# A change to a kernel

A Trainium2 kernel in Tile. Each change is traced through the code before it is run; then its result is given, and at the end why.

## The inputs

From the reference program:

~~~python
D_MODEL = 2048
BATCH = 1
SEQ = 256
DEPTH = 1
SB_HEADS = 8
SB_HEAD_DIM = 128
SB_WIDTH = SB_HEADS * SB_HEAD_DIM
Q_BLOCK = 128
S5_WIDTH = 1024
S5_GROUP = 16
S5_GROUPS = S5_WIDTH // S5_GROUP
S5_STATE = 64
ML_HEADS = 4
ML_HEAD_DIM = 256
ML_WIDTH = ML_HEADS * ML_HEAD_DIM
ML_CHUNK = 64
ML_CONV = 4
N_GROUPS = 4
EXPERTS_PER_GROUP = 8
N_EXPERTS = N_GROUPS * EXPERTS_PER_GROUP
TOP_K = 2
EXPERT_FF = 256
EPS = 1e-6
IN_SIZES = (SB_WIDTH, SB_WIDTH, SB_WIDTH,
            S5_WIDTH,
            ML_WIDTH, ML_WIDTH, ML_WIDTH, ML_WIDTH,
            ML_HEADS, ML_HEADS,
            D_MODEL, D_MODEL, D_MODEL)
IN_COLS = sum(IN_SIZES)
kernel_name = "hybrid_sb_s5_mlstm_hmoe_adaln"
~~~

The reference program's inputs, by name, type and shape:

~~~text
x: float32 [1, 256, 2048]
c: float32 [1, 2048]
norm_mix_g: float32 [1, 2048]
norm_moe_g: float32 [1, 2048]
final_g: float32 [2048]
w_ada: float32 [1, 2048, 12288]
b_ada: float32 [1, 12288]
w_in: float32 [1, 2048, 14344]
ml_conv: float32 [1, 4, 2048]
ml_i_bias: float32 [1, 4]
ml_f_bias: float32 [1, 4]
s5_lam_re: float32 [1, 64, 64]
s5_lam_im: float32 [1, 64, 64]
s5_log_dt: float32 [1, 64]
s5_b_re: float32 [1, 64, 64, 16]
s5_b_im: float32 [1, 64, 64, 16]
s5_c_re: float32 [1, 64, 16, 64]
s5_c_im: float32 [1, 64, 16, 64]
s5_d: float32 [1, 1024]
s5_w_glu: float32 [1, 1024, 1024]
p_sb: float32 [1, 1024, 2048]
p_s5: float32 [1, 1024, 2048]
p_ml: float32 [1, 1024, 2048]
w_out: float32 [1, 2048, 2048]
moe_w_group: float32 [1, 2048, 4]
moe_b_group: float32 [1, 4]
moe_w_router: float32 [1, 2048, 32]
moe_b_router: float32 [1, 32]
moe_w1: float32 [1, 32, 2048, 256]
moe_w3: float32 [1, 32, 2048, 256]
moe_w2: float32 [1, 32, 256, 2048]
~~~

## The kernel

This version passes the check below. Parts that the changes do not touch are left out, as marked.

~~~python
import math
from contextlib import ExitStack
import numpy as np
import concourse.bass as bass
import concourse.tile as tile
from concourse import mybir
from concourse._compat import with_exitstack
F32 = mybir.dt.float32
F32R = mybir.dt.float32r
I32 = mybir.dt.int32
AF = mybir.ActivationFunctionType
ALU = mybir.AluOpType
AX = mybir.AxisListType
PSUM = bass.MemoryType.PSUM
P = 128
D = 2048
T = 256
W = 1024
NE = 32
FF = 256
# ... lines 21 to 36 left out
def kernel_body(ctx: ExitStack, tc: tile.TileContext, A, out, dbg=None):
# ... lines 38 to 44 left out
    def psum(tag, name):
        return ps.tile([P, 512], F32, tag=tag, name=name)
# ... lines 47 to 73 left out
    hT = [cp.tile([P, 16, T], F32R, tag=f"H{i}", name=f"hT{i}") for i in range(2)]
    def load_raw(src_ap, shape, name, rp=None, bufs=None):
        raw = (rp or st).tile([P, 2048], F32, tag="raw", bufs=bufs, name=name)
# ... lines 77 to 86 left out
    def split(src, shape, name):
        hi = st.tile([P, 1024], F32R, tag="hi", name=name + "h")
        lo = st.tile([P, 1024], F32R, tag="lo", name=name + "l")
        names = "abc"[:len(shape)]
        kw = {names[i]: shape[i] for i in range(len(shape))}
        hv, lv = hi, lo
        if len(shape) > 1:
            pat = f"p ({' '.join(names)}) -> p {' '.join(names)}"
            hv, lv = hi.rearrange(pat, **kw), lo.rearrange(pat, **kw)
        nc.scalar.copy(out=hv, in_=src)
        nc.vector.tensor_tensor(out=lv, in0=src, in1=hv.bitcast(F32), op=ALU.subtract)
        return hv, lv
    def wsplit(src_ap, name):
        raw = load_raw(src_ap, (4, 512), name)
        parts = [split(raw[:, 2 * h:2 * h + 2, :], (2, 512), f"{name}_{h}") for h in range(2)]
        return lambda kk: (parts[kk // 2][0][:, kk % 2], parts[kk // 2][1][:, kk % 2])
    def mm3(o, lhs, rhs, start, stop, **kw):
        nc.tensor.matmul(o, lhsT=lhs[0], rhs=rhs[0], start=start, stop=False, **kw)
        nc.tensor.matmul(o, lhsT=lhs[0], rhs=rhs[1], start=False, stop=False, **kw)
        nc.tensor.matmul(o, lhsT=lhs[1], rhs=rhs[0], start=False, stop=stop, **kw)
# ... lines 107 to 110 left out
    class ChanChunk:
        def __init__(self, name, src, nk, mov, tag, evac):
            self.name, self.src, self.nj, self.mov, self.tag, self.evac = name, src, nk // 4, mov, tag, evac
        def step(self, j):
# ... lines 115 to 118 left out
            for kk in range(4):
                wh, wl = w(kk)
# ... lines 121 to 133 left out
    class TokChunk:
        def __init__(self, name, src, nk, mov, tag, evac):
            self.name, self.src, self.nj, self.mov, self.tag, self.evac = name, src, nk // 4, mov, tag, evac
        def run(self):
            b = [psum(self.tag, f"{self.name}_b{i}") for i in range(2)]
            for j in range(self.nj):
                w = wsplit(self.src(j), f"{self.name}_w{j}")
                for kk in range(4):
                    wh, wl = w(kk)
# ... lines 143 to 154 left out
    def transpose(o, i, n):
        nc.tensor.transpose(o, i, ident[:n, :n])
    def scoped(name, **kw):
        es = ExitStack()
        return es, es.enter_context(tc.tile_pool(name=name, bufs=1, reuse_waits="tile", **kw))
# ... lines 160 to 163 left out
    modc = cp.tile([P, 6, 16], F32, name="modc")
    G1 = cp.tile([P, 16], F32, name="G1")
    def ada_cols(v, acc, ncols, kcols):
        pt = psum("ms", f"adac{v}_{kcols}")
        n = ncols // 128
        for q in range(n):
            blk, kk = divmod(q, 4)
# ... lines 171 to 174 left out
    def ada_first(v, j):
        acc = pbp.tile([P, 1024], F32, tag="acc", bufs=1, name=f"acc{v}_{j}")
        a = acc[:, :512]
        for jr in range(4):
            raw = load_raw(A["w_ada"][512 * jr:512 * jr + 512, v * D + 512 * j:v * D + 512 * j + 512]
# ... lines 180 to 187 left out
    def ada_rest():
        for v in (2, 3, 4, 5):
            for half in range(2):
                acc = pbp.tile([P, 1024], F32, tag="acc", bufs=1, name=f"accr{v}_{half}")
                for jr in range(4):
                    for kp in range(2):
                        c0 = v * D + 1024 * half
                        raw = load_raw(A["w_ada"][512 * jr:512 * jr + 512, c0:c0 + 1024]
# ... lines 196 to 211 left out
        for tt in range(2):
            junk = st.tile([P, D], F32, tag="raw", name=f"junk{tt}")
            nc.scalar.activation(junk, x_sb[:, tt, :], AF.Square, accum_out=ss[:, tt:tt + 1])
        nc.scalar.activation(rstd, ss, AF.Sqrt, bias=eps_t, scale=1.0 / D)
        nc.vector.reciprocal(rstd, rstd)
        for tt in range(2):
            nc.vector.tensor_scalar(x_sb[:, tt, :], x_sb[:, tt, :], rstd[:, tt:tt + 1], None, op0=ALU.mult)
    def hT_block(j):
        sl = slice(4 * j, 4 * j + 4)
# ... lines 221 to 223 left out
        for kp in range(2):
            pt = psum("ms", f"xT{j}_{kp}").rearrange("p (k t) -> p k t", k=2)
            for q in range(2):
                kk = 2 * kp + q
# ... lines 228 to 230 left out
            for q in range(2):
                kk = 2 * kp + q
                k = 4 * j + kk
                nc.scalar.activation(h[:, kk, :], pt[:, q, :], AF.Identity, bias=modc[:, 0, k:k + 1],
                                     scale=G1[:, k:k + 1])
        nc.scalar.copy(out=hT[0][:, sl, :], in_=h)
# ... lines 237 to 239 left out
    def s5_params():
# ... lines 241 to 254 left out
        V = nc.vector
        xr, xi = t32(), t32()
        V.tensor_tensor(out=v2(xr), in0=v2(lre), in1=dtb, op=ALU.mult)
        V.tensor_tensor(out=v2(xi), in0=v2(lim), in1=dtb, op=ALU.mult)
# ... lines 259 to 276 left out
        V.tensor_tensor(out=cm1, in0=sh, in1=sh, op=ALU.mult)
# ... lines 278 to 284 left out
        V.tensor_tensor(out=em, in0=em, in1=xc, op=ALU.mult)
        V.tensor_tensor(out=mk, in0=xc, in1=xr, op=ALU.is_equal)
        V.tensor_scalar(em2, er, 1.0, None, op0=ALU.subtract)
        V.tensor_tensor(out=em, in0=em, in1=em2, op=ALU.subtract)
        V.tensor_tensor(out=em, in0=em, in1=mk, op=ALU.mult)
        V.tensor_tensor(out=em, in0=em, in1=em2, op=ALU.add)
        nr, ni, lr = t32(), t32(), t32()
        V.tensor_tensor(out=nr, in0=em, in1=cm1, op=ALU.mult)
        V.tensor_tensor(out=nr, in0=nr, in1=em, op=ALU.add)
        V.tensor_tensor(out=nr, in0=nr, in1=cm1, op=ALU.add)
        V.tensor_tensor(out=ni, in0=er, in1=sn, op=ALU.mult)
        V.tensor_scalar(lr, cm1, 1.0, None, op0=ALU.add)
        V.tensor_tensor(out=lr, in0=lr, in1=er, op=ALU.mult)
        dn, t1, cr, ci = t32(), t32(), t32(), t32()
        V.tensor_tensor(out=dn, in0=lre, in1=lre, op=ALU.mult)
        V.tensor_tensor(out=t1, in0=lim, in1=lim, op=ALU.mult)
        V.tensor_tensor(out=dn, in0=dn, in1=t1, op=ALU.add)
        V.reciprocal(dn, dn)
        V.tensor_tensor(out=cr, in0=nr, in1=lre, op=ALU.mult)
        V.tensor_tensor(out=t1, in0=ni, in1=lim, op=ALU.mult)
        V.tensor_tensor(out=cr, in0=cr, in1=t1, op=ALU.add)
        V.tensor_tensor(out=cr, in0=cr, in1=dn, op=ALU.mult)
        V.tensor_tensor(out=ci, in0=ni, in1=lre, op=ALU.mult)
        V.tensor_tensor(out=t1, in0=nr, in1=lim, op=ALU.mult)
        V.tensor_tensor(out=ci, in0=ci, in1=t1, op=ALU.subtract)
        V.tensor_tensor(out=ci, in0=ci, in1=dn, op=ALU.mult)
        pt = psum("ms", "s5c")
# ... lines 312 to 319 left out
        V.tensor_copy(out=LI, in_=pt[:, 32:64])
        V.tensor_scalar(LIn, pt[:, 32:64], -1.0, None, op0=ALU.mult)
        V.tensor_copy(out=cf, in_=pt[:, 64:128].rearrange("p (r j) -> p r j", r=2))
# ... lines 323 to 352 left out
        for r, nm in enumerate(("s5_c_re", "s5_c_im")):
# ... lines 354 to 358 left out
            for u4 in range(2):
# ... lines 360 to 362 left out
                nc.scalar.copy(out=CT[:, 4 * u4:4 * u4 + 4, r, :], in_=pt)
# ... lines 364 to 367 left out
        pt = psum("ms", "stgT")
        transpose(pt[:, :72], stg, 72)
        tapd = cp.tile([P, 72], F32, name="tapd")
        V.tensor_copy(out=tapd, in_=pt[:, :72])
        s5["tap"] = tapd[:, :64].rearrange("p (w c) -> p w c", w=4)
        s5["d"] = tapd[:, 64:72]
    def ev_copy(dst, c0, scale=None):
        def f(i, b):
            o = dst[:, c0 + 2 * i:c0 + 2 * i + 2, :]
            if scale is None:
                nc.scalar.copy(out=o, in_=b)
            else:
                nc.scalar.activation(o, b, AF.Copy, scale=scale)
        return f
    def ev_conv(dst, c0, q0):
        def f(i, b):
            for m in range(2):
# ... lines 385 to 389 left out
                for s in range(1, 4):
                    nc.vector.scalar_tensor_tensor(o[:, s:], b[:, m, :T - s], tap[:, 3 - s, col:col + 1],
                                                   o[:, s:], op0=ALU.mult, op1=ALU.add)
            o2 = dst[:, 2 * i:2 * i + 2, :]
            nc.scalar.activation(o2, o2, AF.Silu)
        return f
    def ev_tok(dst):
        def f(tt, b):
            nc.scalar.copy(out=dst[:, tt, :], in_=b)
        return f
    TB = 128
    def s5_run():
# ... lines 402 to 405 left out
        V = nc.vector
        for tb in range(T // TB):
# ... lines 408 to 410 left out
            for r in range(2):
                for u4 in range(2):
                    bank = [psum("ms", f"bub{tb}_{r}_{u4}_{q}").rearrange("p (u t) -> p u t", u=4)
                            for q in range(4)]
                    for uu in range(4):
                        ut = 4 * u4 + uu
                        for q in range(4):
                            sl = slice(32 * q, 32 * q + 32)
                            nc.tensor.matmul(bank[q][:, uu, :], lhsT=BT[sl, ut, r, :],
                                             rhs=u_sb[sl, ut, t0:t0 + TB], start=True, stop=True)
                    for q in range(4):
                        nc.scalar.copy(out=buv[:, r, 4 * u4:4 * u4 + 4, q, :], in_=bank[q])
                    yield
            for t in range(TB):
                cur = bu[:, :, :, t]
# ... lines 426 to 434 left out
                V.tensor_tensor(out=pp, in0=pp, in1=qq, op=ALU.add)
                V.tensor_tensor(out=cur, in0=cur, in1=pp, op=ALU.add)
# ... lines 437 to 440 left out
            for u4 in range(2):
                pt = psum("ms", f"yc{tb}_{u4}").rearrange("p (u t) -> p u t", u=4)
                for uu in range(4):
                    ut = 4 * u4 + uu
                    for q in range(4):
                        sl = slice(32 * q, 32 * q + 32)
# ... lines 447 to 449 left out
                for uu in range(4):
                    ut = 4 * u4 + uu
                    o = u_sb[:, ut, t0:t0 + TB]
                    V.scalar_tensor_tensor(o, o, s5["d"][:, ut:ut + 1], pt[:, uu, :], op0=ALU.mult, op1=ALU.add)
# ... lines 454 to 457 left out
        nc.scalar.copy(out=ygs[0], in_=yg)
        V.tensor_tensor(out=ygs[1], in0=yg, in1=ygs[0].bitcast(F32), op=ALU.subtract)
        s5["ygs"] = ygs
        yield
    def glu_chunk(c4, ysp):
        def ev(i, b):
            sg = pbp.tile([P, 2, T], F32, tag="sgb", bufs=2, name=f"glu{c4}_{i}")
# ... lines 465 to 467 left out
            nc.scalar.copy(out=ysp[0][:, c:c + 2, :], in_=sg)
            nc.vector.tensor_tensor(out=ysp[1][:, c:c + 2, :], in0=sg, in1=ysp[0][:, c:c + 2, :].bitcast(F32),
                                    op=ALU.subtract)
        ChanChunk(f"glu{c4}", rows_kp(A["s5_w_glu"], 512 * c4), 8, s5["ygs"], "mm", ev).run()
    ml = {}
    p1 = None
    def gates_chunk():
# ... lines 475 to 479 left out
        wh = p1.tile([P, 16, 8], F32R, name="wifh")
        wl = p1.tile([P, 16, 8], F32R, name="wifl")
        nc.scalar.copy(out=wh, in_=wif)
        nc.vector.tensor_tensor(out=wl, in0=wif, in1=wh.bitcast(F32), op=ALU.subtract)
# ... lines 484 to 486 left out
        pt = psum("ms", "gif")
        for k in range(16):
            mm3(pt[:8, :T], (wh[:, k, :], wl[:, k, :]), (hT[0][:, k, :], hT[1][:, k, :]), k == 0, k == 15)
        g8 = p1.tile([8, T], F32, name="g8")
        nc.scalar.activation(g8, pt[:8, :T], AF.Identity, bias=bias8)
# ... lines 492 to 494 left out
        V = nc.vector
        e4 = p1.tile([4, T], F32, name="e4")
        nc.scalar.activation(e4, f4, AF.Abs)
        nc.scalar.activation(e4, e4, AF.Exp, scale=-1.0)
        nc.scalar.activation(e4, e4, AF.Ln, bias=ones[:4, 0:1])
        V.scalar_tensor_tensor(f4, f4, 0.0, e4, op0=ALU.min, op1=ALU.subtract)
        on4 = cp.tile([4, T], F32, name="on4")
        nc.gpsimd.memset(on4, 1.0)
        V.tensor_tensor_scan(e4, on4, f4, 0.0, op0=ALU.mult, op1=ALU.add)
        F4 = e4
        a4 = i4
        V.tensor_tensor(out=a4, in0=i4, in1=F4, op=ALU.subtract)
        M4 = p1.tile([4, T], F32, name="M4")
        V.tensor_tensor_scan(M4, on4, a4, 0.0, op0=ALU.mult, op1=ALU.max)
        em4 = F4
        V.tensor_tensor(out=em4, in0=F4, in1=M4, op=ALU.add)
        nc.scalar.activation(em4, em4, AF.Exp, scale=-1.0)
        pa = psum("ms", "aT")
# ... lines 513 to 515 left out
        V.tensor_copy(out=acol, in_=pa[:, :8].rearrange("p (s h) -> p s h", s=2))
        ml["M4"], ml["em4"], ml["acol"] = M4, em4, acol
    SEG = ((0, 0, 256), (256, 128, 256))
    def mlstm_den(den_ps, h, hh, S):
        for s in range(2):
            o, t0, t1 = SEG[s]
            nc.tensor.matmul(den_ps[:4, t0:t1], lhsT=colsel[:, h, :], rhs=S[:, o:o + t1 - t0],
                             start=(hh == 0 and s == 0), stop=(hh == 1 and s == 1), skip_group_check=True)
    def mlstm_scores(qt, kt, h, hh):
        V = nc.vector
        pm = psum("ms", f"Mb{h}")
        nc.tensor.matmul(pm[:, :T], lhsT=sel4[:, h, :], rhs=ml["M4"], start=True, stop=True)
        E = p1.tile([P, 384], F32, tag="E", bufs=2, name=f"mlE{h}")
        for s in range(2):
            o, t0, t1 = SEG[s]
            V.tensor_scalar(E[:, o:o + t1 - t0], pm[:, t0:t1], ml["acol"][:, s, h:h + 1], 0.0,
                            op0=ALU.subtract, op1=ALU.max)
        nc.scalar.activation(E, E, AF.Exp, scale=-1.0)
        for o in (0, 256):
            V.tensor_tensor(out=E[:, o:o + 128], in0=E[:, o:o + 128], in1=le, op=ALU.mult)
        pk = psum("ms", f"kq{h}")
        for s in range(2):
            o, t0, t1 = SEG[s]
            for d in range(2):
                nc.tensor.matmul(pk[:, o:o + t1 - t0], lhsT=kt[:, 2 * hh + d, 128 * s:128 * s + 128],
                                 rhs=qt[:, 2 * hh + d, t0:t1], start=(d == 0), stop=(d == 1))
        S = p1.tile([P, 384], F32, tag="mlS", bufs=2, name=f"mlS{h}")
        V.scalar_tensor_tensor(S, pk[:, :384], 256.0 ** -0.5, E, op0=ALU.mult, op1=ALU.mult)
        return S
    def mlstm_out(h, hh, S, v_sb, o_sb, rec4, yd):
        V = nc.vector
        pn = psum("ms", f"num{h}").rearrange("p (v t) -> p v t", v=2)
        for vt in range(2):
            c0 = 256 * hh + 128 * vt
# ... lines 550 to 553 left out
        pr = psum("ms", f"rb{h}")
        nc.tensor.matmul(pr[:, :T], lhsT=sel4[:, h, :], rhs=rec4, start=True, stop=True)
        y = p1.tile([P, 2, T], F32, tag="mly", name=f"mly{h}")
        for vt in range(2):
            V.tensor_tensor(out=y[:, vt, :], in0=o_sb[:, 2 * hh + vt, :], in1=pr[:, :T], op=ALU.mult)
        V.tensor_tensor(out=y, in0=y, in1=pn, op=ALU.mult)
        nc.gpsimd.dma_start(out=yd[:, 2 * h:2 * h + 2, :], in_=y)
    def mlstm_rec(den_ps):
        V = nc.vector
        r4 = p1.tile([4, T], F32, tag="f4", name="r4")
        nc.scalar.activation(r4, den_ps[:4, :T], AF.Abs)
        V.tensor_tensor(out=r4, in0=r4, in1=ml["em4"], op=ALU.max)
        V.reciprocal(r4, r4)
        return r4
    def sb_head(h, hh, qt, kt, v_sb, yd):
        V = nc.vector
        pz = psum("ms", f"z{h}")
        for s in range(2):
            o, t0, t1 = SEG[s]
            nc.tensor.matmul(pz[:, o:o + t1 - t0], lhsT=kt[:, hh, 128 * s:128 * s + 128], rhs=qt[:, hh, t0:t1],
                             start=True, stop=True)
        z = pz[:, :384]
        l = p1.tile([P, 384], F32, tag="E", bufs=2, name=f"sbl{h}")
        nc.scalar.activation(l, z, AF.Abs)
        nc.scalar.activation(l, l, AF.Exp, scale=-1.0)
        nc.scalar.activation(l, l, AF.Ln, bias=ones[:, 0:1])
        sp = p1.tile([P, 384], F32, tag="sbs", bufs=2, name=f"sbs{h}")
        V.scalar_tensor_tensor(sp, z, 0.0, l, op0=ALU.max, op1=ALU.add)
        V.scalar_tensor_tensor(l, z, 0.0, l, op0=ALU.min, op1=ALU.subtract)
        for o in (0, 256):
            V.tensor_tensor(out=sp[:, o:o + 128], in0=sp[:, o:o + 128], in1=lt, op=ALU.mult)
        pr = psum("ms", f"rest{h}")
# ... lines 586 to 588 left out
        V.tensor_tensor(out=l, in0=l, in1=pr[:, :384], op=ALU.subtract)
# ... lines 590 to 592 left out
        py = psum("ms", f"sy{h}")
        for s in range(2):
            o, t0, t1 = SEG[s]
            nc.tensor.matmul(py[:, t0:t1], lhsT=v_sb[:, s, 128 * hh:128 * hh + 128], rhs=l[:, o:o + t1 - t0],
                             start=(s == 0), stop=(s == 1))
        y = p1.tile([P, T], F32, tag="sby", bufs=2, name=f"sby{h}")
        nc.scalar.copy(out=y, in_=py[:, :T])
# ... lines 600 to 607 left out
    early = [ChanChunk(f"u{i}", rows4(w_in, COL["u"] + 512 * i), 16, hT, "mm", ev_copy(u_sb, 4 * i))
# ... lines 609 to 618 left out
    for _ in s5g:
# ... lines 620 to 646 left out
    for i in range(2):
        mq, mk = qk_tile("mlq", i), qk_tile("mlk", i)
        for nm, t in (("mlq", mq), ("mlk", mk)):
            ChanChunk(f"{nm}{i}", rows4(w_in, COL[nm] + 512 * i), 16, hT, "mm",
                      ev_conv(t, 4 * i, 8 * (nm == "mlk"))).run()
        SS = [mlstm_scores(mq, mk, 2 * i + hh, hh) for hh in range(2)]
        mv = p1.tile([P, 2, 512], F32, tag=f"v{i}", name=f"mlv{i}")
        TokChunk(f"mlv{i}", rows4(w_in, COL["mlv"] + 512 * i), 16, hT, "mm", ev_tok(mv)).run()
        den = psum("ms", f"den{i}")
        for hh in range(2):
            mlstm_den(den, 2 * i + hh, hh, SS[hh])
        rec4 = mlstm_rec(den)
        mo = p1.tile([P, 4, T], F32, tag=f"o{i}", name=f"mlo{i}")
        ChanChunk(f"mlo{i}", rows4(w_in, COL["mlo"] + 512 * i), 16, hT, "mm", ev_sig(mo)).run()
        for hh in range(2):
            mlstm_out(2 * i + hh, hh, SS[hh], mv, mo, rec4, ymld)
    for i in range(2):
        sq, sk = qk_tile("sbq", i), qk_tile("sbk", i)
        for nm, t, sc in (("sbq", sq, 128.0 ** -0.5), ("sbk", sk, None)):
            ChanChunk(f"{nm}{i}", rows4(w_in, COL[nm] + 512 * i), 16, hT, "mm", ev_copy(t, 0, sc)).run()
        sv = p1.tile([P, 2, 512], F32, tag=f"v{i}", name=f"sbv{i}")
        TokChunk(f"sbv{i}", rows4(w_in, COL["sbv"] + 512 * i), 16, hT, "mm", ev_tok(sv)).run()
        for hh in range(4):
            todo.append(lambda h=4 * i + hh, hh=hh, sq=sq, sk=sk, sv=sv: sb_head(h, hh, sq, sk, sv, ysbd))
# ... lines 671 to 677 left out
    def ytiles(nm):
        return [pz["p"].tile([P, 8, T], F32R, tag=f"Y{i}", bufs=2, name=f"{nm}{i}") for i in range(2)]
    def yload(nm, yd):
        y = ytiles(nm)
        raw = load_raw(yd, (8, T), nm + "r")
        nc.scalar.copy(out=y[0], in_=raw)
        nc.vector.tensor_tensor(out=y[1], in0=raw, in1=y[0].bitcast(F32), op=ALU.subtract)
        return y
    def branch(bi, g, pmat, mk, late):
        ysp = None if late else mk()
        for c4 in range(4):
            sgs = []
            def ev_g(i, b, c4=c4, sgs=sgs):
                sg = pbp.tile([P, 2, T], F32, tag="sgb", bufs=2, name=f"sg{g}{c4}{i}")
                nc.scalar.activation(sg, b, AF.Sigmoid)
                sgs.append(sg)
            def ev_p(i, b, c4=c4, sgs=sgs):
# ... lines 695 to 699 left out
                else:
                    nc.vector.tensor_tensor(out=sg, in0=sg, in1=b, op=ALU.mult)
                    nc.vector.tensor_tensor(out=mt, in0=mt, in1=sg, op=ALU.add)
            ChanChunk(f"{g}{c4}", rows4(w_in, COL[g] + 512 * c4), 16, hT, "mm", ev_g).run()
            if ysp is None:
# ... lines 705 to 708 left out
            ChanChunk(f"p{g}{c4}", rows_kp(A[pmat], 512 * c4), 8, ysp, "mm", ev_p).run()
    branch(0, "g_ml", "p_ml", lambda: yload("yml", ymld), True)
    branch(1, "g_sb", "p_sb", lambda: yload("ysb", ysbd), False)
    for _ in s5r:
# ... lines 713 to 720 left out
    for _ in adag:
# ... lines 722 to 725 left out
    for c4 in range(4):
        sl = slice(4 * c4, 4 * c4 + 4)
        nc.scalar.copy(out=mh[0][:, sl, :], in_=mT[:, sl, :])
        nc.vector.tensor_tensor(out=mh[1][:, sl, :], in0=mT[:, sl, :], in1=mh[0][:, sl, :].bitcast(F32),
                                op=ALU.subtract)
# ... lines 731 to 733 left out
    V = nc.vector
    pd = pool("pd", bufs=1, reuse_waits="tile")
    x1 = pd.tile([P, 2, D], F32, name="x1")
    nc.sync.dma_start(out=x1, in_=A["x"].rearrange("(t p) d -> p t d", p=P))
    grow = dr.tile([2, D], F32, name="grow")
    def gate_row(i, v):
        nc.gpsimd.dma_start(out=grow[i].rearrange("(j q k) -> q j k", q=P, k=4),
                            in_=modc[:, v, :].rearrange("p (j k) -> p j k", k=4))
        dst = pd.tile([P, D], F32, tag="gb", name=f"gb{v}")
        nc.gpsimd.dma_start(out=dst, in_=grow[i].rearrange("(o c) -> o c", o=1).to_broadcast([P, D]))
        return dst
    gb1 = gate_row(0, 2)
    wr = pd.tile([P, 16, 36], F32, name="wr")
    for nm, n, o in (("moe_w_group", 4, 0), ("moe_w_router", 32, 4)):
        wt = pd.tile([P, 4, 4 * n], F32, tag="jk", bufs=2, name=f"{nm}_t")
        nc.gpsimd.dma_start(out=wt, in_=A[nm].rearrange("(j p k) c -> p j (k c)", p=P, k=4))
        nc.gpsimd.tensor_copy(out=wr[:, :, o:o + n], in_=wt.rearrange("p j (k c) -> p (j k) c", k=4))
    rb = pd.tile([1, 36], F32, name="rb")
    nc.gpsimd.dma_start(out=rb[:, 0:4], in_=A["moe_b_group"].rearrange("(o c) -> o c", o=1))
    nc.gpsimd.dma_start(out=rb[:, 4:36], in_=A["moe_b_router"].rearrange("(o c) -> o c", o=1))
    G2 = cp.tile([P, 16], F32, name="G2")
    V.scalar_tensor_tensor(G2, modc[:, 4, :], 1.0, gmoe.rearrange("p j k -> p (j k)"), op0=ALU.add, op1=ALU.mult)
    wg = pd.tile([P, 16, 36], F32, name="wg")
    V.tensor_tensor(out=wg, in0=wr, in1=G2[:, :, None].to_broadcast([P, 16, 36]), op=ALU.mult)
    ssp = cp.tile([P, 2, 4], F32, name="ssp")
    L2 = pd.tile([P, 36], F32, name="L2")
    def shift_logits():
        pt = psum("ms", "l2r")
        for k in range(16):
            nc.tensor.matmul(pt[:1, :36], lhsT=modc[:, 3, k:k + 1], rhs=wr[:, k, :], start=(k == 0), stop=(k == 15))
        row = pd.tile([1, 36], F32, name="l2row")
        V.tensor_tensor(out=row, in0=pt[:1, :36], in1=rb, op=ALU.add)
        pt = psum("ms", "l2b")
        nc.tensor.matmul(pt[:, :36], lhsT=ones[0:1, :], rhs=row, start=True, stop=True)
        V.tensor_copy(out=L2, in_=pt[:, :36])
    L1 = pd.tile([P, 2, 36], F32, name="L1")
    def ev_out(c4):
        def f(tt, b):
            sl = slice(512 * c4, 512 * c4 + 512)
            tmp = pd.tile([P, 512], F32, tag="jk", bufs=2, name=f"ot{c4}{tt}")
            V.tensor_tensor(out=tmp, in0=b, in1=gb1[:, sl], op=ALU.mult)
            V.tensor_tensor(out=x1[:, tt, sl], in0=x1[:, tt, sl], in1=tmp, op=ALU.add)
            sq = pd.tile([P, 512], F32, tag="sq", name=f"sq1_{c4}{tt}")
            nc.scalar.activation(sq, x1[:, tt, sl], AF.Square, accum_out=ssp[:, tt, c4:c4 + 1])
            pt = psum("ms", f"x1T{c4}{tt}").rearrange("p (k t) -> p k t", k=4)
            for kk in range(4):
                transpose(pt[:, kk, :], x1[:, tt, 512 * c4 + kk:512 * c4 + 512:4], P)
            xt = pd.tile([P, 4, 128], F32, tag="x1T", bufs=2, name=f"x1Ts{c4}{tt}")
            V.tensor_copy(out=xt, in_=pt)
            pt = psum("ms", f"logits{c4}{tt}")
            for kk in range(4):
                nc.tensor.matmul(pt[:, :36], lhsT=xt[:, kk, :], rhs=wg[:, 4 * c4 + kk, :], start=(kk == 0),
                                 stop=(kk == 3))
            if c4 == 0:
                V.tensor_copy(out=L1[:, tt, :], in_=pt[:, :36])
            else:
                V.tensor_tensor(out=L1[:, tt, :], in0=L1[:, tt, :], in1=pt[:, :36], op=ALU.add)
# ... lines 791 to 793 left out
    for c4 in range(4):
        TokChunk(f"wo{c4}", rows_kp(A["w_out"], 512 * c4), 16, mh, "mm", ev_out(c4)).run()
    def rstd_of(ssparts, nm):
        r = cp.tile([P, 2], F32, name=nm)
        V.tensor_reduce(out=r, in_=ssparts, axis=AX.X, op=ALU.add)
        nc.scalar.activation(r, r, AF.Sqrt, bias=eps_t, scale=1.0 / D)
# ... lines 800 to 803 left out
    def sm(shape, nm):
        return pd.tile(shape, F32, name=nm)
    lg = sm([P, 2, 36], "lg")
    for tt in range(2):
        V.scalar_tensor_tensor(lg[:, tt, :], L1[:, tt, :], r2[:, tt:tt + 1], L2, op0=ALU.mult,
                               op1=ALU.add)
    G = lg[:, :, 0:4]
    E = lg[:, :, 4:36].rearrange("p t (g e) -> p t g e", g=4)
    def first_max(src, n, iot, nm):
        mx = sm([P, 2], nm + "mx")
        V.tensor_reduce(out=mx, in_=src, axis=AX.X, op=ALU.max)
        oh = sm([P, 2, n], nm + "oh")
        mn = sm([P, 2], nm + "mn")
        V.tensor_tensor(out=oh, in0=src, in1=mx[:, :, None].to_broadcast([P, 2, n]), op=ALU.is_equal)
        V.scalar_tensor_tensor(oh, oh, -100.0, iot[:, None, :].to_broadcast([P, 2, n]), op0=ALU.mult, op1=ALU.add)
        V.tensor_reduce(out=mn, in_=oh, axis=AX.X, op=ALU.min)
        V.tensor_tensor(out=oh, in0=oh, in1=mn[:, :, None].to_broadcast([P, 2, n]), op=ALU.is_equal)
        return mx, oh
    gm, oh = first_max(G, 4, iota4, "g")
    prk = psum("ms", "rank")
    nc.tensor.matmul(prk[:, 0:4], lhsT=lt, rhs=oh[:, 0, :], start=True, stop=True)
    nc.tensor.matmul(prk[:, 4:8], lhsT=ones, rhs=oh[:, 0, :], start=True, stop=False)
    nc.tensor.matmul(prk[:, 4:8], lhsT=lt, rhs=oh[:, 1, :], start=False, stop=True)
    xs = [cp.tile([P, 2, D], F32R, tag=f"H{i}", name=f"xs{i}") for i in range(2)]
    def xs_piece(tt, c):
        sl = slice(1024 * c, 1024 * c + 1024)
        nc.scalar.activation(xs[0][:, tt, sl], x1[:, tt, sl], AF.Copy, scale=r2[:, tt:tt + 1])
        V.scalar_tensor_tensor(xs[1][:, tt, sl], x1[:, tt, sl], r2[:, tt:tt + 1], xs[0][:, tt, sl].bitcast(F32),
                               op0=ALU.mult, op1=ALU.subtract)
    xs_piece(0, 0)
    rk4 = sm([P, 2, 4], "rk4")
    V.tensor_tensor(out=rk4, in0=prk[:, :8].rearrange("p (t g) -> p t g", t=2), in1=oh, op=ALU.mult)
    rank = sm([P, 2], "rank_t")
    V.tensor_reduce(out=rank, in_=rk4, axis=AX.X, op=ALU.add)
    sel = pd.tile([P, 2, 4, 128], F32R, name="sel")
    def sel_group(g):
        for tt in range(2):
            V.tensor_scalar(sel[:, tt, g, :], iota, rank[:, tt:tt + 1], oh[:, tt, g:g + 1], op0=ALU.is_equal,
                            op1=ALU.mult)
    sel_group(0)
# ... lines 844 to 873 stand in the diff
    gw = sm([P, 2], "gw")
    V.tensor_reduce(out=gw, in_=ex, axis=AX.X, op=ALU.add)
    V.reciprocal(gw, gw)
    eg4 = sm([P, 2, 8, 4], "eg4")
    V.tensor_tensor(out=eg4, in0=E.rearrange("p t g e -> p t e g"),
                    in1=oh[:, :, None, :].to_broadcast([P, 2, 8, 4]), op=ALU.mult)
    eg = sm([P, 2, 8], "eg")
    V.tensor_reduce(out=eg, in_=eg4, axis=AX.X, op=ALU.add)
    v1, oh1 = first_max(eg, 8, iota8, "e1")
    e2 = sm([P, 2, 8], "e2")
    V.scalar_tensor_tensor(e2, oh1, -3.0e38, eg, op0=ALU.mult, op1=ALU.add)
    v2, oh2 = first_max(e2, 8, iota8, "e2_")
    dd = sm([P, 2], "dd")
    V.tensor_tensor(out=dd, in0=v2, in1=v1, op=ALU.subtract)
    nc.scalar.activation(dd, dd, AF.Exp)
    w1t = sm([P, 2], "w1t")
    V.tensor_scalar(w1t, dd, 1.0, None, op0=ALU.add)
    V.reciprocal(w1t, w1t)
    V.tensor_tensor(out=w1t, in0=w1t, in1=gw, op=ALU.mult)
    V.tensor_tensor(out=dd, in0=dd, in1=w1t, op=ALU.mult)
    V.tensor_tensor(out=oh1, in0=oh1, in1=w1t[:, :, None].to_broadcast([P, 2, 8]), op=ALU.mult)
    V.tensor_tensor(out=oh2, in0=oh2, in1=dd[:, :, None].to_broadcast([P, 2, 8]), op=ALU.mult)
    within = sm([P, 2, 8], "within")
    V.tensor_tensor(out=within, in0=oh1, in1=oh2, op=ALU.add)
    gg = pd.tile([P, 4, 8], F32, name="gg")
    def slot_gates(g):
        pg = psum("ms", f"gg{g}")
        for tt in range(2):
            nc.tensor.matmul(pg[:, :8], lhsT=sel[:, tt, g, :].bitcast(F32), rhs=within[:, tt, :],
                             start=(tt == 0), stop=(tt == 1))
        V.tensor_copy(out=gg[:, g, :], in_=pg[:, :8])
    def sel_T(g):
        pt = psum("ms", f"selT{g}")
        for tt in range(2):
            transpose(pt[:, 128 * tt:128 * tt + 128], sel[:, tt, g, :].bitcast(F32), P)
        o = pd.tile([P, T], F32R, tag="selT", bufs=2, name=f"selTs{g}")
        nc.scalar.copy(out=o, in_=pt[:, :T])
        return o
# ... lines 912 to 914 left out
    cnt_ps = psum("ms", "cnt")
    for tt in range(2):
        nc.tensor.matmul(cnt_ps[:1, 0:4], lhsT=ones[:, 0:1], rhs=oh[:, tt, :], start=(tt == 0), stop=(tt == 1))
    big = pd.tile([1, 4], F32, name="big")
    cnt2 = pd.tile([1, 2], F32, name="cnt2")
    V.tensor_reduce(out=cnt2[:, 0:1], in_=cnt_ps[:1, 0:4], axis=AX.X, op=ALU.max)
    V.tensor_scalar(big, cnt_ps[:1, 0:4], 128.5, 8.0, op0=ALU.is_ge, op1=ALU.mult)
    V.tensor_tensor(out=big, in0=big, in1=iota4[:1], op=ALU.mult)
    V.tensor_reduce(out=cnt2[:, 1:2], in_=big, axis=AX.X, op=ALU.max)
    cnti = pd.tile([1, 2], I32, name="cnti")
    V.tensor_copy(out=cnti, in_=cnt2)
    nraw = [0]
    def moe_raw(name):
        nraw[0] += 1
        rp = st if nraw[0] % 5 in (0, 2, 4) else pd
        return rp.tile([P, 2048], F32, tag="raw", bufs=3 if rp is st else 2, name=name)
    def moe_w13(e, j):
        raw = moe_raw(f"w13_{e}_{j}").rearrange("p (w k f) -> p w k f", w=2, k=4)
        for wi, nm in enumerate(("moe_w1", "moe_w3")):
            nc.sync.dma_start(out=raw[:, wi], in_=A[nm][e, 512 * j:512 * j + 512, :]
                              .rearrange("(p k) f -> p k f", k=4))
        parts = [split(raw[:, :, 2 * h:2 * h + 2, :].rearrange("p w k f -> p k w f"), (2, 2, 256),
                       f"w13_{e}_{j}_{h}") for h in range(2)]
# ... lines 938 to 988 stand in the diff
        V.tensor_tensor(out=t, in0=py[c], in1=gb2[:, sl], op=ALU.mult)
        nc.scalar.copy(out=yh[0][:, sl], in_=t)
        V.tensor_tensor(out=yh[1][:, sl], in0=t, in1=yh[0][:, sl].bitcast(F32), op=ALU.subtract)
    def combine(lhs, rhs, nm, c, after=None):
        sl = slice(512 * c, 512 * c + 512)
        for tt in range(2):
            pt = psum("ms", f"sc{nm}{tt}{c}")
            for i, r in enumerate(rhs):
                nc.tensor.matmul(pt, lhsT=lhs[:, 128 * tt:128 * tt + 128], rhs=r[:, sl],
                                 start=(i == 0), stop=(i == len(rhs) - 1))
            V.tensor_tensor(out=x1[:, tt, sl], in0=x1[:, tt, sl], in1=pt, op=ALU.add)
            if after is not None:
                after(c, tt, sl)
    def overflow():
        load = dict(min_val=0, skip_runtime_bounds_check_because="counted in the kernel")
        _, (nmax,) = nc.values_load_multi_w_load_instructions(cnti[0:1, 0:1], max_val=T, **load)
        with tc.If(nmax > 128):
            _, (e0,) = nc.values_load_multi_w_load_instructions(cnti[0:1, 1:2], engines=[mybir.EngineType.SP],
                                                                max_val=24, **load)
            rk2 = pd.tile([P, 2], F32, name="rk2")
            V.tensor_scalar(rk2, rank, 128.0, None, op0=ALU.subtract)
            so = pd.tile([P, 2, 128], F32R, tag="x1T", bufs=2, name="so")
            for tt in range(2):
                V.tensor_scalar(so[:, tt, :], iota, rk2[:, tt:tt + 1], None, op0=ALU.is_equal)
            soT = pd.tile([P, T], F32, tag="x1T", bufs=2, name="soT")
            pt = psum("ms", "soTp")
            for tt in range(2):
                transpose(pt[:, 128 * tt:128 * tt + 128], so[:, tt, :].bitcast(F32), P)
            nc.scalar.copy(out=soT, in_=pt[:, :T])
            go = pd.tile([P, 8], F32, name="go")
            pt = psum("ms", "gop")
# ... lines 1020 to 1023 left out
            xo = pd.tile([P, 16, P], F32, tag="XG0", bufs=2, name="xo")
            for k in range(16):
                c0 = 512 * (k // 4) + k % 4
                pt = psum("ms", f"xo{k}")
                for i in range(2):
                    for tt in range(2):
                        nc.tensor.matmul(pt[:, :128], lhsT=xs[i][:, tt, c0:c0 + 509:4], rhs=so[:, tt, :],
                                         start=(i == 0 and tt == 0), stop=(i == 1 and tt == 1))
                nc.scalar.activation(xo[:, k, :], pt[:, :128], AF.Identity, bias=modc[:, 3, k:k + 1],
                                     scale=G2[:, k:k + 1])
            py2 = [psum("mm", f"yo{c}") for c in range(4)]
            for el in range(8):
                ph = psum("ms", f"ho{el}")
                for j in range(4):
                    raw = st.tile([P, 2048], F32, tag="raw", name=f"o13_{el}_{j}")
                    rv = raw.rearrange("p (w k f) -> p w k f", w=2, k=4)
                    for wi, nm in enumerate(("moe_w1", "moe_w3")):
                        nc.sync.dma_start(out=rv[:, wi], in_=A[nm][bass.ds(e0 + el, 1), 512 * j:512 * j + 512, :]
                                          .rearrange("o (p k) f -> p (o k) f", k=4))
                    for kk in range(4):
                        k = 4 * j + kk
                        nc.tensor.matmul(ph, lhsT=xo[:, k, :], rhs=rv[:, :, kk, :], start=(k == 0), stop=(k == 15))
                s1 = pd.tile([P, FF], F32, tag="s1", bufs=2, name=f"so1_{el}")
                nc.scalar.activation(s1, ph[:, :FF], AF.Silu)
                V.scalar_tensor_tensor(s1, ph[:, FF:], go[:, el:el + 1], s1, op0=ALU.mult, op1=ALU.mult)
                pt = psum("ms", f"hoT{el}")
                for f in range(2):
                    transpose(pt[:, 128 * f:128 * f + 128], s1[:, 128 * f:128 * f + 128], P)
                ho = pd.tile([P, 2, P], F32, tag="hh0", bufs=2, name=f"ho_{el}")
                nc.scalar.copy(out=ho, in_=pt[:, :T].rearrange("p (f s) -> p f s", f=2))
                for f in range(2):
                    raw = st.tile([P, 2048], F32, tag="raw", name=f"o2_{el}_{f}")
                    nc.sync.dma_start(out=raw, in_=A["moe_w2"][bass.ds(e0 + el, 1), 128 * f:128 * f + 128, :]
                                      .rearrange("o p n -> p (o n)"))
                    for c in range(4):
                        nc.tensor.matmul(py2[c], lhsT=ho[:, f, :], rhs=raw[:, 512 * c:512 * c + 512],
                                         start=(el == 0 and f == 0), stop=(el == 7 and f == 1))
            yo = pd.tile([P, D], F32, tag="XG1", bufs=2, name="yo")
            for c in range(4):
                V.tensor_tensor(out=yo[:, 512 * c:512 * c + 512], in0=py2[c], in1=gb2[:, 512 * c:512 * c + 512],
# ... lines 1064 to 1090 stand in the diff
    ss3 = cp.tile([P, 2, 4], F32, name="ss3")
# ... lines 1092 to 1098 stand in the diff
    r3 = rstd_of(ss3, "r3")
    for tt in range(2):
        for h in range(2):
            sl = slice(1024 * h, 1024 * h + 1024)
            V.scalar_tensor_tensor(x1[:, tt, sl], x1[:, tt, sl], r3[:, tt:tt + 1], fg[:, sl], op0=ALU.mult,
                                   op1=ALU.mult)
            nc.sync.dma_start(out=out[128 * tt:128 * tt + 128, sl], in_=x1[:, tt, sl])
_SHAPES = dict(
    x=(T, D), c=(D,), norm_mix_g=(D,), norm_moe_g=(D,), final_g=(D,), w_ada=(D, 6 * D), b_ada=(6 * D,),
    w_in=(D, 14344), ml_conv=(4, 2 * W), ml_i_bias=(4,), ml_f_bias=(4,), s5_lam_re=(64, 64), s5_lam_im=(64, 64),
    s5_log_dt=(64,), s5_b_re=(64, 64, 16), s5_b_im=(64, 64, 16), s5_c_re=(64, 16, 64), s5_c_im=(64, 16, 64),
    s5_d=(W,), s5_w_glu=(W, W), p_sb=(W, D), p_s5=(W, D), p_ml=(W, D), w_out=(D, D), moe_w_group=(D, 4),
    moe_b_group=(4,), moe_w_router=(D, 32), moe_b_router=(32,), moe_w1=(NE, D, FF), moe_w3=(NE, D, FF),
    moe_w2=(NE, FF, D))
def kernel(**inputs):
    import concourse.bacc as bacc
    from concourse.bass_utils import run_bass_kernel_spmd
    nc = bacc.Bacc("TRN2", target_bir_lowering=False, num_devices=1)
    arrays, args = {}, {}
    for name, shape in list(_SHAPES.items()) + [("consts", (P, CONST_COLS))]:
# ... lines 1119 to 1122 left out
    out = nc.dram_tensor("out_0_dram", (T, D), F32, kind="ExternalOutput").ap()
# ... lines 1124 to 1126 left out
    return r.results[0]["out_0_dram"].reshape(1, T, D)
~~~

## The check

Each version is built for the chip and then run in the instruction-level simulator with its race detector on. The run must end, and the outputs must be finite and agree with the reference within bounds. A version can fail by a data race, a semaphore race, a deadlock, NaN or inf, wrong values, a read of memory that it has not written, or a refusal by the build. The simulator fills memory that was never written with NaN and refuses most reads of bytes that still belong to an earlier tile. Tile gives a tile its slot at its first write; tiles of one tag take their slots in the order in which the code first writes them, while other ready work may be reordered; a deadlock over slots is found when the kernel is built. The race detector takes semaphore waits and drains, with what follows from them, as order. Queue order serves between TensorE's matmuls and transposes, except in the row-tile case below; on another engine it does not order a compute instruction's write after an earlier compute instruction's read, whatever the distance. It also counts as data races, when nothing orders them, two engines on one PSUM bank and 32-partition quadrant, reads included; two matmuls from different row tiles of one tiling mode into one bank and quadrant; and two Pool instructions in which different Q7 cores both read or both write the same 16 partitions, the cores being counted from each operand's start partition. A wait on an engine's compute instruction covers its earlier compute instructions. Most reads of SBUF or PSUM bytes last written under another tensor's name are refused, padding included.

## Change 1, to the kernel above

~~~diff
--- before.py
+++ after.py
@@ -844,30 +844,31 @@
     xs_piece(1, 0)
     xs_piece(0, 1)
     xs_piece(1, 1)
-    def gather(g):
-        XG = [pd.tile([P, 16, P], F32R, tag=f"XG{i}", bufs=2, name=f"XG{i}_{g}") for i in range(2)]
-        for j in range(4):
-            pt = psum("ms", f"xg{g}{j}").rearrange("p (k s) -> p k s", k=4)
-            for kk in range(4):
-                for i in range(2):
-                    for tt in range(2):
-                        nc.tensor.matmul(pt[:, kk, :], lhsT=xs[i][:, tt, 512 * j + kk:512 * j + 512:4],
-                                         rhs=sel[:, tt, g, :], start=(i == 0 and tt == 0),
-                                         stop=(i == 1 and tt == 1))
-            h = pd.tile([P, 4, P], F32, tag="x1T", bufs=2, name=f"hg{g}{j}")
-            for kk in range(4):
-                k = 4 * j + kk
-                if kk % 2 == 0:
-                    nc.scalar.activation(h[:, kk, :], pt[:, kk, :], AF.Identity, bias=modc[:, 3, k:k + 1],
-                                         scale=G2[:, k:k + 1])
-                else:
-                    V.tensor_scalar(h[:, kk, :], pt[:, kk, :], G2[:, k:k + 1], modc[:, 3, k:k + 1], op0=ALU.mult,
-                                    op1=ALU.add)
-            xh, xl = (XG[i][:, 4 * j:4 * j + 4, :] for i in range(2))
-            nc.scalar.copy(out=xh, in_=h)
-            V.tensor_tensor(out=xl, in0=h, in1=xh.bitcast(F32), op=ALU.subtract)
-        return XG
-    XG = gather(0)
+    def gather_tiles(g):
+        return [pd.tile([P, 16, P], F32R, tag=f"XG{i}", bufs=2, name=f"XG{i}_{g}") for i in range(2)]
+    def gather(XG, g, j):
+        pt = psum("ms", f"xg{g}{j}").rearrange("p (k s) -> p k s", k=4)
+        for kk in range(4):
+            for i in range(2):
+                for tt in range(2):
+                    nc.tensor.matmul(pt[:, kk, :], lhsT=xs[i][:, tt, 512 * j + kk:512 * j + 512:4],
+                                     rhs=sel[:, tt, g, :], start=(i == 0 and tt == 0),
+                                     stop=(i == 1 and tt == 1))
+        h = pd.tile([P, 4, P], F32, tag="x1T", bufs=2, name=f"hg{g}{j}")
+        for kk in range(4):
+            k = 4 * j + kk
+            if kk % 2 == 0:
+                nc.scalar.activation(h[:, kk, :], pt[:, kk, :], AF.Identity, bias=modc[:, 3, k:k + 1],
+                                     scale=G2[:, k:k + 1])
+            else:
+                V.tensor_scalar(h[:, kk, :], pt[:, kk, :], G2[:, k:k + 1], modc[:, 3, k:k + 1], op0=ALU.mult,
+                                op1=ALU.add)
+        xh, xl = (XG[i][:, 4 * j:4 * j + 4, :] for i in range(2))
+        nc.scalar.copy(out=xh, in_=h)
+        V.tensor_tensor(out=xl, in0=h, in1=xh.bitcast(F32), op=ALU.subtract)
+    XG = gather_tiles(0)
+    for j in range(4):
+        gather(XG, 0, j)
     ex = sm([P, 2, 4], "ex")
     V.tensor_tensor(out=ex, in0=G, in1=gm[:, :, None].to_broadcast([P, 2, 4]), op=ALU.subtract)
     nc.scalar.activation(ex, ex, AF.Exp)
@@ -938,51 +939,51 @@
         def get(kk):
             return tuple(parts[kk // 2][i][:, kk % 2].rearrange("p w f -> p (w f)") for i in range(2))
         return get
-    def expert_in(e, XG):
-        g, el = divmod(e, 8)
-        ph = psum("ms", f"h{e}")
-        for j in range(4):
-            w = moe_w13(e, j)
+    class Expert:
+        def __init__(self, e, XG):
+            self.e, self.XG = e, XG
+            self.g, self.el = divmod(e, 8)
+            self.ph = psum("ms", f"h{e}")
+        def step_in(self, j):
+            w = moe_w13(self.e, j)
             for kk in range(4):
                 k = 4 * j + kk
-                mm3(ph, (XG[0][:, k, :], XG[1][:, k, :]), w(kk), k == 0, k == 15)
-        s1 = pd.tile([P, FF], F32, tag="s1", bufs=2, name=f"s1_{e}")
-        nc.scalar.activation(s1, ph[:, :FF], AF.Silu)
-        V.scalar_tensor_tensor(s1, ph[:, FF:], gg[:, g, el:el + 1], s1, op0=ALU.mult, op1=ALU.mult)
-        pt = psum("ms", f"hT{e}")
-        for f in range(2):
-            transpose(pt[:, 128 * f:128 * f + 128], s1[:, 128 * f:128 * f + 128], P)
-        hh = [pd.tile([P, 2, 128], F32R, tag=f"hh{i}", bufs=2, name=f"hh{i}_{e}") for i in range(2)]
-        pv = pt[:, :256].rearrange("p (f s) -> p f s", f=2)
-        nc.scalar.copy(out=hh[0], in_=pv)
-        V.tensor_tensor(out=hh[1], in0=pv, in1=hh[0].bitcast(F32), op=ALU.subtract)
-        return hh
-    def expert_out(e, hh, py):
-        el = e % 8
-        w = []
-        for f in range(2):
+                mm3(self.ph, (self.XG[0][:, k, :], self.XG[1][:, k, :]), w(kk), k == 0, k == 15)
+        def hidden(self):
+            e, ph = self.e, self.ph
+            s1 = pd.tile([P, FF], F32, tag="s1", bufs=2, name=f"s1_{e}")
+            nc.scalar.activation(s1, ph[:, :FF], AF.Silu)
+            V.scalar_tensor_tensor(s1, ph[:, FF:], gg[:, self.g, self.el:self.el + 1], s1, op0=ALU.mult, op1=ALU.mult)
+            self.s1 = s1
+        def hidden_T(self):
+            e, s1 = self.e, self.s1
+            pt = psum("ms", f"hT{e}")
+            for f in range(2):
+                transpose(pt[:, 128 * f:128 * f + 128], s1[:, 128 * f:128 * f + 128], P)
+            self.hh = hh = [pd.tile([P, 2, 128], F32R, tag=f"hh{i}", bufs=2, name=f"hh{i}_{e}") for i in range(2)]
+            pv = pt[:, :256].rearrange("p (f s) -> p f s", f=2)
+            nc.scalar.copy(out=hh[0], in_=pv)
+            V.tensor_tensor(out=hh[1], in0=pv, in1=hh[0].bitcast(F32), op=ALU.subtract)
+        def step_out(self, f, py):
+            e, el, hh = self.e, self.el, self.hh
             raw = moe_raw(f"w2_{e}_{f}")
             nc.sync.dma_start(out=raw, in_=A["moe_w2"][e, 128 * f:128 * f + 128, :])
-            w.append(raw)
-        for f in range(2):
             for half in range(2):
-                wh, wl = split(w[f][:, 1024 * half:1024 * half + 1024], (1024,), f"w2s_{e}_{f}_{half}")
+                wh, wl = split(raw[:, 1024 * half:1024 * half + 1024], (1024,), f"w2s_{e}_{f}_{half}")
                 for c in range(2):
                     sl = slice(512 * c, 512 * c + 512)
                     mm3(py[2 * half + c], (hh[0][:, f], hh[1][:, f]), (wh[:, sl], wl[:, sl]),
                         el == 0 and f == 0, el == 7 and f == 1)
-    def last_out(e, hh, py):
-        w = []
-        for half in range(2):
+        def last_out(self, half, py):
+            e, hh = self.e, self.hh
             raw = moe_raw(f"w2_{e}_{half}").rearrange("p (f c) -> p f c", f=2)
             nc.sync.dma_start(out=raw, in_=A["moe_w2"][e, :, 1024 * half:1024 * half + 1024]
                               .rearrange("(f p) c -> p f c", p=P))
-            w.append(raw)
-        for c in range(4):
-            sl = slice(512 * (c % 2), 512 * (c % 2) + 512)
-            wh, wl = split(w[c // 2][:, :, sl], (2, 512), f"w2s_{e}_{c}")
-            for f in range(2):
-                mm3(py[c], (hh[0][:, f], hh[1][:, f]), (wh[:, f], wl[:, f]), False, f == 1)
+            for c in (2 * half, 2 * half + 1):
+                sl = slice(512 * (c % 2), 512 * (c % 2) + 512)
+                wh, wl = split(raw[:, :, sl], (2, 512), f"w2s_{e}_{c}")
+                for f in range(2):
+                    mm3(py[c], (hh[0][:, f], hh[1][:, f]), (wh[:, f], wl[:, f]), False, f == 1)
     def evac(yh, g, py, c):
         sl = slice(512 * c, 512 * c + 512)
         t = pd.tile([P, 512], F32, tag="jk", bufs=2, name=f"yt{g}_{c}")
@@ -1064,27 +1065,44 @@
                                 op=ALU.mult)
             for c in range(4):
                 combine(soT, [yo], "o", c)
-    pend = None
-    for g in range(4):
-        py = [psum("mm", f"y{g}_{c}") for c in range(4)]
-        cur, XGn = XG, None
-        for el in range(8):
-            e = 8 * g + el
-            hh = expert_in(e, cur)
-            (last_out if e == NE - 1 else expert_out)(e, hh, py)
-            if el == 0 and pend is not None:
-                sT = sel_T(g - 1)
-                for c in range(4):
-                    combine(sT, pend, str(g - 1), c)
-            if el == 4 and g < 3:
+    def ytiles2(g):
+        return [pd.tile([P, D], F32R, tag=f"Y{i}", name=f"yh{i}_{g}") for i in range(2)]
+    XGs = {0: XG}
+    ex = Expert(0, XG)
+    ex.step_in(0)
+    pend = py = None
+    for e in range(NE):
+        g, el = divmod(e, 8)
+        done = el == 0 and g > 0
+        if done:
+            pend = ytiles2(g - 1)
+        for j in range(1, 4):
+            ex.step_in(j)
+            if done:
+                for c in ((0, 1), (2,), (3,))[j - 1]:
+                    evac(pend, g - 1, py, c)
+        ex.hidden()
+        if e == 24:
+            overflow()
+        if el == 0:
+            py = [psum("mm", f"y{g}_{c}") for c in range(4)]
+        if done:
+            sT = sel_T(g - 1)
+        if el in (1, 2) and g > 0:
+            for c in (2 * el - 2, 2 * el - 1):
+                combine(sT, pend, str(g - 1), c)
+        if 3 <= el <= 6 and g < 3:
+            if el == 3:
+                XGs[g + 1] = gather_tiles(g + 1)
                 slot_gates(g + 1)
-                XG = gather(g + 1)
-        if g < 3:
-            pend = [pd.tile([P, D], F32R, tag=f"Y{i}", name=f"yh{i}_{g}") for i in range(2)]
-            for c in range(4):
-                evac(pend, g, py, c)
-        if g == 2:
-            overflow()
+            gather(XGs[g + 1], g + 1, el - 3)
+        cur = ex
+        if e + 1 < NE:
+            ex = Expert(e + 1, XGs[(e + 1) // 8])
+            ex.step_in(0)
+        cur.hidden_T()
+        for f in range(2):
+            (cur.last_out if e == NE - 1 else cur.step_out)(f, py)
     sT = sel_T(3)
     fg = pd.tile([P, D], F32, tag="XG0", bufs=2, name="fg")
     nc.gpsimd.dma_start(out=fg, in_=A["final_g"].rearrange("(o c) -> o c", o=1).to_broadcast([P, D]))
@@ -1092,7 +1110,7 @@
     def square(c, tt, sl):
         sq = pd.tile([P, 512], F32, tag="sq", name=f"sq{tt}{c}")
         nc.scalar.activation(sq, x1[:, tt, sl], AF.Square, accum_out=ss3[:, tt, c:c + 1])
-    pend = [pd.tile([P, D], F32R, tag=f"Y{i}", name=f"yh{i}_3") for i in range(2)]
+    pend = ytiles2(3)
     for c in range(4):
         evac(pend, 3, py, c)
         combine(sT, pend, "3", c, square)
~~~

### Trace

**Step 1. Hunks in order.**
- Hunk 1: `gather(g)` becomes `gather_tiles(g)` plus `gather(XG, g, j)`. It touches tags XG0/XG1 (bufs 2), x1T (bufs 2), and an "ms" bank per j.
- Hunk 2: `expert_in`, `expert_out` and `last_out` become methods of `Expert`. It touches the "ms" banks `h{e}` and `hT{e}`, tags s1, hh0, hh1, raw, hi, lo, and "mm" banks `py`.
- Hunk 3: the main loop is pipelined. `step_in(0)` of e+1 is issued before `hidden_T` of e. Evacuation, combine, gather and `overflow()` move.
- Hunk 4: the last `pend` comes from `ytiles2(3)`, tag Y0/Y1.

**Step 2. Gather: is every piece written before it is read?**
`XG = gather_tiles(0)` is followed by `gather(XG, 0, j)` for j=0..3, which covers k=0..15. For g=0, `3 <= el <= 6 and g < 3` calls j=0,1,2,3 at e=3,4,5,6. Expert 8 is built at e=7 with `XGs[(e + 1) // 8]` = XGs[1], complete by then. The middle trip has XGs[2] at e=11..14 and expert 16 at e=15. The last has XGs[3] at e=19..22 and expert 24 at e=23. At g=3 no gather runs, and e=31 builds no new expert. All 16 columns are written.

**Step 3. XG slots.**
There are two slots. XGs[2] is first written at e=11, while XGs[1] serves experts 8..15. XGs[0] was last read by `step_in(3)` of expert 7. XGs[3] at e=19 takes the place of XGs[1], last read by expert 15. At e=24 `xo` and `yo` want XG0 and XG1 slots. XGs[2] was last read by expert 23, and XGs[3] holds the other slot until expert 31. After that, `fg` finds the `xo` slot or XGs[3]'s slot free. No wait points forward.

**Step 4. The name `ex`.**
`ex = sm([P, 2, 4], "ex")` is rebound by `ex = Expert(0, XG)`. The softmax reads `V.tensor_reduce(out=gw, in_=ex...)` earlier in the trace, so it received the tile. `cur = ex` is taken before `ex = Expert(e + 1, ...)`, so `cur.hidden_T()` works on expert e.

**Step 5. Can the early `ph` of e+1 block the "ms" banks?**
The bank count is in left-out lines. For an ordinary e, say 5, the first writes are: gather bank `xg12`, then `h6` from `step_in(0)`, then `hT5`, then at e=6 steps 1..3 extend `h6`, and `hidden` reads it. Between the first write and last read of `h6`, only `hT5` takes a bank. `hT5` needs only `s1_5`, which is written earlier, and its two readers depend on no later tile. Two banks suffice here. `s5_run` in the same "ms" tag fills `bank = [psum("ms", ...) for q in range(4)]`, interleaved over uu, so likely at least four exist. At e=8, `selT0` comes after `hidden` has read `h8`, and the `sc` banks at e=9 come after `hidden` of 9. No cycle over banks arises.

**Step 6. Accumulation groups.**
`step_in(0)` starts `h{e+1}` at `k == 0`, and `k == 15` stops it in `step_in(3)`. Transposes and `py` matmuls in between write other banks, since two live tiles never share one. The `first_mm` clearing of the Trainium skill's PSUM page is confined to a bank, so the open group keeps its bits. For `py`, each of four banks gets start only at `el == 0 and f == 0`. Stop comes at `el == 7 and f == 1`, and for e=31 `last_out` uses `False, f == 1`, with half 0 covering c=0,1 and half 1 covering c=2,3. Each product appears once.

**Step 7. Old and new `py`.**
At e=8, `done` is true. j=1 evacuates c=0,1, j=2 evacuates c=2, and j=3 evacuates c=3. All read the old `py`, whose last matmuls were issued in `step_out(1, py)` of e=7. Only then does `py = [psum("mm", ...)]` rebind, and the first write is in `step_out(0)` of expert 8. The "mm" slots wait on reads issued earlier. At e=24 the order is evacuation of group 2, then `overflow()` with `py2` in four "mm" slots, then the new `py`. With four slots, `py2` finds them free.

**Step 8. `pend`, `sT` and tag Y.**
`pend` of group 0 is written at e=8 and read at e=9 (c=0,1) and e=10 (c=2,3). The indices from `(2 * el - 2, 2 * el - 1)` are exactly 0..3. The next Y write is at e=16. Group 2 goes through e=24,25,26, and `ytiles2(3)` comes after the loop. `sT` is built at e=8 by `sel_T(g - 1)` and keeps its value to e=10; the name is not rebound between. Group 3 is combined at the tail. Every group is added once.

**Step 9. `overflow()` moved behind `ex.hidden()` of expert 24: what is live across it?**
`s1_24` is written by `hidden` and read by `hidden_T` after the If. Inside, `so1_{el}` takes tag "s1", bufs 2, eight times. Could a second `so1` wait on `s1_24`, whose reader stands after the block? Tile takes slots from a free pool rather than by fixed turn. `s1_24` holds one slot, and `so1_0` takes the other and frees it after its two transposes. `so1_1` then takes it, up to `so1_7`. Each release lies inside the block, so the eight pass through one slot. A strictly rotating allocator would lock here, and this is the tightest place.

**Step 10. Other tags in the If.**
hh0: `hh0_24` is not yet written, and `hh0_23` was read by `step_out` of expert 23, so `ho` has room. x1T: the last `hg` was at e=22, so `so` and `soT` fit the two slots. "ms": `h24` has been read and `h25` is not open, since `Expert(e + 1)` comes later. raw: each w13 raw has been read by its splits. `go` and `rk2` are untouched. `combine(soT, [yo], "o", c)` adds to x1 before group 2's combine, which only changes rounding order.

**Step 11. Gates and selectors.**
`hidden` of expert 8 reads `gg[:, 1, 0:1]`, written by `slot_gates(1)` at e=3. Group 0's call and the other `sel_group` calls are in left-out lines. The old code needed `sel` of g+1 one expert later than now, at el 4 instead of 3. The lines between stand before the loop, so every `sel` write printed or hidden there precedes both points.

**Step 12. Raw, hi, lo, s1, hh rotation.**
`step_out` loads one raw, splits it twice and multiplies. Its matmuls need `hh`, produced by `hidden_T` just before. The hi/lo tiles of `step_in(0)` are freed by matmuls earlier in PE order. `s1_{e+1}` is written after `hidden_T(e)`. Operands keep their shapes: `raw[:, 1024 * half:...]` is 1024 wide, and `raw[:, :, sl]` is (2, 512). Engines and memories are unchanged, and no Pool access is added.

**Step 13. Bank sharing and ordering.**
Evacuation on VectorE reads a finished `py` bank while PE writes `h8` in another. Interleaved reads of `ph` by ScalarE (`ph[:, :FF]`) and VectorE (`ph[:, FF:]`) share a bank, but the second also reads `s1` written by the first, which orders them.

**Step 14. Weighing.**
No certain fault was found. The riskiest new access is `s1_24` held across the If while `so1_*` rotates in the same tag, closed by free-pool slots and by `so1` being released inside the block. A lock there is the remaining doubt. The forecast is that the version passes.

Verdict before the run: it passes the check (chance of passing: 88 in 100).

### Result

The version deadlocked.

~~~text
DeadlockException: Deadlock detected!
Tile so1_0_16244 (needed by I-16095, BassTileConditionalBlock from kernel.py::1006) is waiting for a slot of tag 's1' of pool 'pd' (bufs=2); only 1 of that tag's slots is held (by s1_24_16085), but this control-flow block can't start until as many are free as its body uses.
Tile w2_25_0_16839 (needed by I-16840, InstDMACopy from kernel.py::970) is waiting for a slot of tag 'raw' of pool 'pd' (bufs=2); all of that tag's slots are held by w13_25_2_16743, w2_24_1_16698.
If the tiles on a line above must be live at the same time, raise bufs= for their tag or give some of them another tag.
  line 1142, in kernel: with tile.TileContext(nc) as tc:
~~~

## Trying a fix

The first line says that the conditional block cannot start until as many `s1` slots are free as its body uses. The body writes `so1_0` to `so1_7` under `tag="s1", bufs=2`, so both slots must be free; `s1_24` holds one. The change placed `overflow()` between `ex.hidden()`, which writes `s1_24`, and `cur.hidden_T()`, which reads it after the block: a cycle. Step 9 wrongly let eight tiles pass through one slot. The second line likely follows: `w13_25_2` and `w2_24_1` hold both `pd` raw slots while work behind the block waits. The block must need no `s1` slot. Calling it before `hidden` leaves `h24` in an "ms" bank; after `hidden_T`, `hh0_24` holds an `hh0` slot. Tag `jk` has two wide enough slots, idle after group 2's `evac`.

~~~diff
--- before.py
+++ after.py
@@ -1045,5 +1045,5 @@
                         k = 4 * j + kk
                         nc.tensor.matmul(ph, lhsT=xo[:, k, :], rhs=rv[:, :, kk, :], start=(k == 0), stop=(k == 15))
-                s1 = pd.tile([P, FF], F32, tag="s1", bufs=2, name=f"so1_{el}")
+                s1 = pd.tile([P, FF], F32, tag="jk", bufs=2, name=f"so1_{el}")
                 nc.scalar.activation(s1, ph[:, :FF], AF.Silu)
                 V.scalar_tensor_tensor(s1, ph[:, FF:], go[:, el:el + 1], s1, op0=ALU.mult, op1=ALU.mult)
~~~

The block now asks for two `jk` slots, and the last `yt2` tiles are read before it, so `s1_24` may stay live. A `jk` slot holds 512 columns against 256 needed, so space does not grow. Of the other tags of the body, `XG0` and `XG1` need one slot each, and `hh0`, `x1T`, "mm" and "ms" are free after group 2's evacuation and `hidden`. A tile in left-out lines or a fault hidden after the block remains the risk. Chance of passing: 88 in 100.

The patched version passed the check.

The run bears out the first message line. It also supports the guess about the second: the patch leaves every `raw` tile and the `raw` slot count alone, and the build no longer stops there, so that line was no separate fault. The patch cures the fault for the check (it was not run on a chip) and keeps the order that the change set out: `overflow()` and the early `step_in(0)` stay where the change put them. "The block must need no `s1` slot" is too strong: a call while no `s1` tile is live would also do. "ms" and "mm" room rests on left-out counts.

## Why change 1 failed

The rule comes from the message: a control-flow block starts only when, apart from the slots that tiles used in its body already hold, as many slots of a tag are free as its body uses, so slots freed inside the body do not help it start. Before the change `overflow()` stood after expert 23's `expert_out` and group 2's evacuation, with expert 24 not yet begun. Each earlier `s1` tile then had its readers, the transposes, before the block.

On a chip. The build stops while the instructions are being ordered, so no program exists and nothing reaches a chip.

The trace in hindsight. Step 9 went wrong. It reached the right tile and asked the right question, then closed it with "Tile takes slots from a free pool rather than by fixed turn". It assumed that slots granted tile by tile inside the If are enough for the block to start. A block that is scheduled as a discrete unit should have made this doubt the main finding, though the exact count over the whole body appears only in the message.

Step 10 asked for "room" in the other tags, not for all the slots the body uses at the block's start. Its hh0 and x1T conclusions still stand, since the earlier tiles of those tags have their readers before the block, and the patched version passed with them unchanged.

Step 10 also says that adding the overflow part to `x1` before group 2's combine "only changes rounding order". That order did not change: the old loop also ran `overflow()` after group 2's evacuation and combined group 2 only in the next group's `el == 0` turn.

Step 14 ranked this place as the riskiest yet forecast a pass.

To carry over. When a change moves a Tile `If` block, list each tag its body allocates and check that every tile of that tag first written before the block has its last reader before the block too, or that enough slots remain beside it, counting the slots the body uses as all needed at its start.
